# A change to a kernel

A Trainium2 kernel in raw Bass. Each change is traced through the code before it is run; then its result is given, and at the end why.

## The inputs

From the reference program:

~~~python
D_MODEL = 1024
BATCH = 1
SEQ = 256
DEPTH = 1
D_PLE = 256
D_MIX = D_MODEL
S5_WIDTH = D_MIX // 2
S5_GROUP = 16
S5_GROUPS = S5_WIDTH // S5_GROUP
S5_STATE = 64
RWKV_WIDTH = D_MIX - S5_WIDTH
RWKV_HEAD = 64
RWKV_HEADS = RWKV_WIDTH // RWKV_HEAD
D_IN = S5_WIDTH + 3 * RWKV_WIDTH
DECAY_LORA = 64
ICLR_LORA = 64
GATE_LORA = 128
RWKV_GN_EPS = 64e-5
N_EXPERTS = 32
TOP_K = 4
D_FF = D_MODEL
SWIGLU_LIMIT = 7.0
SWIGLU_ALPHA = 1.702
MOE_BLOCK = 256
RMS_EPS = 1e-6
LAMBDA_RE_MAX = -1e-4
kernel_name = 'hybrid_s5_rwkv7_moe_ple_layer'
~~~

The reference program's inputs, by name, type and shape:

~~~text
x: float32 [1, 256, 1024]
p: float32 [1, 1, 256, 256]
norm_mix_g: float32 [1, 1024]
w_in: float32 [1, 1024, 2048]
s5_lam_re: float32 [1, 32, 64]
s5_lam_im: float32 [1, 32, 64]
s5_log_dt: float32 [1, 32]
s5_b_re: float32 [1, 32, 64, 16]
s5_b_im: float32 [1, 32, 64, 16]
s5_c_re: float32 [1, 32, 16, 64]
s5_c_im: float32 [1, 32, 16, 64]
s5_d: float32 [1, 512]
s5_w_glu: float32 [1, 512, 512]
rwkv_mu_rkv: float32 [1, 3, 512]
rwkv_mu_wag: float32 [1, 3, 1024]
rwkv_w0: float32 [1, 512]
rwkv_w1: float32 [1, 1024, 64]
rwkv_w2: float32 [1, 64, 512]
rwkv_a0: float32 [1, 512]
rwkv_a1: float32 [1, 1024, 64]
rwkv_a2: float32 [1, 64, 512]
rwkv_g1: float32 [1, 1024, 128]
rwkv_g2: float32 [1, 128, 512]
rwkv_k_k: float32 [1, 512]
rwkv_k_a: float32 [1, 512]
rwkv_r_k: float32 [1, 8, 64]
rwkv_ln_w: float32 [1, 512]
rwkv_ln_b: float32 [1, 512]
w_out: float32 [1, 1024, 1024]
norm_moe_g: float32 [1, 1024]
router_w: float32 [1, 1024, 32]
router_b: float32 [1, 32]
exp_w_gate: float32 [1, 32, 1024, 1024]
exp_b_gate: float32 [1, 32, 1024]
exp_w_up: float32 [1, 32, 1024, 1024]
exp_b_up: float32 [1, 32, 1024]
exp_w_down: float32 [1, 32, 1024, 1024]
exp_b_down: float32 [1, 32, 1024]
norm_ple_g: float32 [1, 1024]
ple_w_proj: float32 [1, 256, 1024]
ple_w_gate: float32 [1, 1024, 1024]
final_norm_g: float32 [1024]
~~~

## The kernel

This version passes the check below. Parts that the changes do not touch are left out, as marked.

~~~python
from contextlib import ExitStack
import numpy as np
import concourse.bass as bass
from concourse import mybir
P = 128
T = 256
D = 1024
KD = D // P
W = 512
FT = W // P
TT = T // P
CH = 64
# ... lines 13 to 15 left out
E = 32
TOPK = 4
SLOTS = 64
MAX_PASS = T // SLOTS
GROUP = 4
RUN = 4
NC = 3 * KD // RUN
SLOT = RUN * 1024
UNIT = 1024
ARENA = 47
# ... lines 26 to 29 left out
I32 = mybir.dt.int32
U32 = mybir.dt.uint32
ALU = mybir.AluOpType
ACT = mybir.ActivationFunctionType
AX = mybir.AxisListType
INV_2PI = float(1.0 / (2.0 * np.pi))
ROUND = float(1.5 * 2 ** 23)
PI_A, PI_B = 6.28125, float(2 * np.pi - 6.28125)
PI = 3.1415925
DECAY = float(np.exp(-0.5))
C_ID, C_ONES, C_TRI, C_HEAD, C_IOTA = 0, 128, 256, 384, 512
C_ID2, C_SU, C_UI, C_SU1 = 640, 704, 768, 832
C_LEV = 896
# ... lines 43 to 49 stand in the diff
               ("ln_w", FT), ("ln_b", FT), ("s5_d", FT), ("g_moe", KD), ("g_ple", KD),
               ("lam_re", NJ), ("lam_im", NJ), ("log_dt", NJ), ("g_moe_run", KD)):
    PARAMS[_n] = (sum(c for _, c in PARAMS.values()), _c)
NPARAM = sum(c for _, c in PARAMS.values())
def constants():
    p = np.arange(P)
    c = np.zeros((P, NCONST), np.float32)
    c[:, C_ID:C_ID + P] = np.eye(P)
# ... lines 58 to 60 left out
    c[:, C_IOTA:C_IOTA + P] = np.arange(P) % SLOTS
    s, t = p[:, None] % CH, np.arange(CH)[None, :]
    c[:, C_ID2:C_ID2 + CH] = s == t
    c[:, C_SU:C_SU + CH] = s < t
    c[:, C_UI:C_UI + CH] = s <= t
    c[:, C_SU1:C_SU1 + CH] = (s < t) & (s // 2 == t // 2)
    for n in range(LEVELS):
        b = 2 << n
# ... lines 69 to 74 stand in the diff
        def sb(name, shape, dt=F32):
            return ctx.enter_context(nc.sbuf_tensor(name, shape, dt))
        def sem(name):
            return ctx.enter_context(nc.semaphore(name))
        arena = sb("arena", [P, ARENA * UNIT])
        con = sb("con", [P, NCONST])
        par = sb("par", [P, NPARAM + 2])
# ... lines 82 to 87 left out
        small = sb("small", [P, 2 * TT])
# ... lines 89 to 91 left out
        banks = [ctx.enter_context(nc.psum_tensor(f"bank{i}", [P, 512], F32)) for i in range(8)]
        def un(i, n=1):
            return arena[:, i * UNIT:(i + n) * UNIT]
# ... lines 95 to 101 left out
        ident = con[:, C_ID:C_ID + P]
# ... lines 103 to 123 left out
        lw, la, lg = feat(31), feat(32), feat(33)
# ... lines 125 to 131 left out
        X, Y, Wk, Mx, MO = units(36), units(38), units(40), units(44), units(26)
# ... lines 133 to 138 left out
        x2 = x_tok
        wout = [un(8 + 2 * c, 2).rearrange("p (k n) -> p k n", n=D) for c in range(4)]
        ring = [un(RUN * c, RUN).rearrange("p (k n) -> p k n", n=D) for c in range(NC)]
        win = [un(2 * c, 2).rearrange("p (k n) -> p k n", n=T) for c in range(8)]
        pT = lora_hidden.rearrange("p (k t) -> p k t", k=2)
        wproj = un(29, 2).rearrange("p (k n) -> p k n", n=D)
        router = un(41)[:, 0:KD * E].rearrange("p (k e) -> p k e", k=KD)
        x2T = un(27, 2).rearrange("p (k t) -> p k t", k=KD)
        logits = [banks[6][:, 0:E], banks[7][:, 0:E]]
# ... lines 148 to 153 stand in the diff
            return row.rearrange("p (c m k) -> p c m k", k=GROUP, m=P)
        s = {n: sem(n) for n in (
            "params_in", "consts_in", "s5_in", "xT_in", "lora_in", "glu_in", "x_in",
            "eps_ready", "sq_ready", "rms_summed", "rms_root", "kk_root", "var_root", "h_ready", "mixed", "dh_ready", "proj_done", "proj_copied",
            "lora1_done", "lora_hidden_ready", "lora2_done", "lora2_copied",
            "s5_scalar", "s5_vector", "pads_clear", "cpad_ready",
            "g_built", "g_padded", "o_built", "o_padded", "taps_done", "taps_ready", "g_turned", "g_copied",
            "stacked", "ustack_ready", "mag_ready", "table_arg", "table_ready", "into_done", "phase_off",
            "phase_on", "s5_out_done", "s5_y", "s5_gelu", "glu_done", "glu_sig", "mix_s5_ready",
            "kk_ready", "kk_squared", "kk_summed", "decay_ready", "exp_ready", "scaled", "rk_ready",
            "rk_summed", "bonus_ready", "scores_done", "scores_copied", "turn_done", "turned", "y_turned",
            "w_done", "w_copied", "xy_done", "xy_ready", "mo_ready",
# ... lines 166 to 175 stand in the diff
            def link(ins):
                n[0] += 1
                ins.then_inc(s[name], 1)
                eng.wait_ge(s[name], n[0])
            return link
        def mm(out, lhsT, rhs, start, stop):
            return nc.tensor.matmul(out, lhsT, rhs, start=start, stop=stop, skip_group_check=True)
        def pair(out, lhsT, rhs, start=True, stop=True):
            for h in range(2):
                a = slice(h * CH, (h + 1) * CH)
                last = mm(out[a], lhsT[a], rhs[a], start, stop)
            return last
        OUT_BANK = (2, 3, 0, 1)
        SCORE_BANK = (4, 6, 0, 4, 6)
        INTO_BANK = ((2, 3), (6, 7))
        LORA_BANK = (5, 2, 5)
        def turn_x2(t, half):
# ... lines 193 to 198 left out
        def chunk_src(c, e):
# ... lines 200 to 204 left out
        def slot(c):
            return un(RUN * c, RUN)
        with nc.Block() as block:
            @block.sync
            def _(sp):
                sp.dma_start(par[:, 0:NPARAM], io["params"]).then_inc(s["params_in"], 16)
                sp.dma_start(xT[:, :, :], io["xT"].rearrange("(k p) t -> p k t", p=P)).then_inc(s["xT_in"], 16)
                sp.dma_start(con[:, :], io["consts"]).then_inc(s["consts_in"], 16)
                w = io["w_in"].rearrange("(k p) n -> p k n", p=P)
                for n, q in enumerate(order):
                    sp.dma_start(win[q][:, :, :], w[:, :, q * T:(q + 1) * T]).then_inc(win_in[q], 16)
                    if n == 1:
                        sp.dma_start(lora1[:, :, :], io["lora1"].rearrange("(k p) n -> p k n", p=P)).then_inc(s["lora_in"], 16)
                        sp.dma_start(lora2[:, :], io["lora2"]).then_inc(s["lora_in"], 16)
                sp.dma_start(wglu[:, :, :], io["w_glu"].rearrange("(k p) n -> p k n", p=P)).then_inc(s["glu_in"], 16)
                sp.wait_ge(s["proj_done"], 8)
                wo = io["w_out"].rearrange("(c k p) n -> c p k n", p=P, k=2)
                sp.dma_start(wout[3][:, :, :], wo[3]).then_inc(wout_in, 16)
                sp.wait_ge(s["rk_summed"], 1)
                sp.dma_start(router[:, :, :], io["router_w"].rearrange("(k p) e -> p k e", p=P)).then_inc(s["glu_in"], 16)
# ... lines 225 to 227 left out
                    sp.dma_start(wout[c][:, :, :], wo[c]).then_inc(wout_in, 16)
                sp.wait_ge(s["scaled"], 3)
                for c in (0, 4, 5):
                    sp.dma_start(slot(c), chunk_src(c, 0)).then_inc(chunk_in[c], 16)
                sp.wait_ge(s["lora2_done"], 6)
# ... lines 233 to 238 stand in the diff
                sp.dma_start(x_tok[:, :, :], io["x"].rearrange("(t p) d -> p t d", p=P)).then_inc(s["x_in"], 16)
                for c in (1,):
                    sp.dma_start(slot(c), chunk_src(c, 0)).then_inc(chunk_in[c], 16)
            @block.gpsimd
            def _(pool):
                pool.dma_start(bb[:, 0, :], io["s5_b_re"]).then_inc(s["s5_in"], 16)
# ... lines 245 to 250 stand in the diff
                A = nc.scalar.activation
                def clear(a, n):
                    A(un(a, n), par[:, NPARAM:NPARAM + 1].to_broadcast([P, n * UNIT]), ACT.Copy, scale=0.0).then_inc(s["pads_clear"], 1)
                act.wait_ge(s["eps_ready"], 1)
                clear(45, 1)
# ... lines 256 to 268 left out
                A(root, banks[7][:, 0:T], ACT.Sqrt, bias=par[:, NPARAM:NPARAM + 1], scale=1.0 / D).then_inc(s["rms_root"], 1)
# ... lines 270 to 276 left out
                for m in range(2):
                    for g in range(2):
                        a, o = half(g)
                        A(cpad[a, m, :, o], cc[a, m, :].rearrange("p (j c) -> p j c", c=16), ACT.Copy, scale=(1.0, -1.0)[m]).then_inc(s["cpad_ready"], 1)
                def copy_proj(n):
# ... lines 282 to 289 left out
                    A(dst, src, ACT.Copy).then_inc(s["proj_copied"], 1)
                def lora_out(m):
                    dst, bias = ((lw, "w0"), (la, "a0"), (lg, None))[m]
                    if m == 0:
                        act.wait_ge(s["h_ready"], KD)
# ... lines 295 to 310 left out
                A(lora_hidden[CH:P, 0:T], banks[4][CH:P, 0:T], ACT.Copy).then_inc(s["lora_hidden_ready"], 1)
# ... lines 312 to 315 left out
                for m in range(2):
                    act.wait_ge(s["g_built"], m + 1)
                    for g in range(2):
                        a, o = half(g)
                        A(gpad[m][a, :, :, o].rearrange("p j n c -> p n j c"), gprod[m][a], ACT.Copy).then_inc(s["g_padded"], 1)
# ... lines 321 to 329 left out
                A(lw[:, :, :], lw[:, :, :], ACT.Exp).then_inc(s["exp_ready"], 1)
# ... lines 331 to 336 left out
                for m in range(2):
                    act.wait_ge(s["o_built"], m + 1)
                    for g in range(2):
                        a, o = half(g)
                        A(opad[m][a, :, :, o], oprod[m][a], ACT.Copy, scale=(1.0, -1.0)[m]).then_inc(s["o_padded"], 1)
# ... lines 342 to 347 left out
                A(tcos[:, :, :], tcos[:, :, :], ACT.Copy, scale=-2.0, bias=1.0).then_inc(s["table_ready"], 1)
                A(mag_run[:, :, 1:NK], s5p[:, 15, :][:, :, None].to_broadcast([P, NJ, NK - 1]), ACT.Copy).then_inc(s["mag_ready"], 1)
# ... lines 350 to 357 left out
                for m in range(2):
                    for q in range(4):
                        act.wait_ge(s["g_turned"], 4 * m + q + 1)
                        A(gturn[m][:, 4 * q:4 * q + 4, :], banks[2 + q].rearrange("p (j q) -> p j q", q=P), ACT.Copy).then_inc(s["g_copied"], 1)
                for b in range(2):
                    act.wait_ge(s["stacked"], b + 1)
                    A(ustack[:, 8 * b:8 * b + 8, :], banks[2 + b].rearrange("p (j k) -> p j k", k=NK), ACT.Copy).then_inc(s["ustack_ready"], 1)
                copy_proj(6)
                copy_proj(7)
                for lev in range(LEVELS):
                    for b in range(2):
                        act.wait_ge(s["w_done"], 2 * lev + b + 1)
                        A(Wk[:, 8 * b:8 * b + 8, :], banks[4 + b].rearrange("p (u t) -> p u t", t=CH), ACT.Copy).then_inc(s["w_copied"], 1)
                    if 1 <= lev <= 3:
                        for b in range(2):
                            act.wait_ge(s["turn_done"], 2 * lev + b - 1)
                            A((Bs, Ks, Vs)[lev - 1][:, 8 * b:8 * b + 8, :], banks[b].rearrange("p (u t) -> p u t", t=CH), ACT.Copy).then_inc(s["turned"], 1)
                act.wait_ge(s["s5_y"], 4)
                A(ys5[:, :, :], ys5[:, :, :], ACT.Gelu_apprx_tanh).then_inc(s["s5_gelu"], 1)
                for c in range(NCH):
                    act.wait_ge(s["u0_done"], c + 1)
                    A(u0[:, :], banks[0][:, 0:FT * CH], ACT.Copy).then_inc(s["u0_ready"], 1)
# ... lines 380 to 383 left out
                    A(uu[:, :], banks[1][:, 0:FT * CH], ACT.Copy).then_inc(s["u_ready"], 1)
# ... lines 385 to 387 left out
                    A(yT[:, :, c * CH:(c + 1) * CH], banks[5][:, 0:FT * CH].rearrange("p (f t) -> p f t", t=CH), ACT.Copy).then_inc(s["y_copied"], 1)
# ... lines 389 to 393 left out
                for t in range(TT):
                    o = slice(t * P, (t + 1) * P)
                    if t:
                        act.wait_ge(s["centred"], 2)
                        A(ysq[:, :, o], yc[:, :, o], ACT.Square).then_inc(s["y_squared"], 1)
                    act.wait_ge(s["var_done"], t + 1)
                    A(yrs[:, :, o], banks[7].rearrange("p (f t) -> p f t", t=P), ACT.Sqrt,
                      bias=par[:, NPARAM + 1:NPARAM + 2], scale=1.0 / CH).then_inc(s["var_root"], 1)
                for t in range(TT):
                    act.wait_ge(s["x2_ready"], 2 * t + 2)
                    link(A(xn[t], x2[:, t, :], ACT.Square, accum_out=ssq[:, t:t + 1]))
                    A(inv[:, t:t + 1], ssq[:, t:t + 1], ACT.Sqrt, bias=par[:, NPARAM:NPARAM + 1], scale=1.0 / D).then_inc(s["x2_root"], 1)
                    if t == 0:
                        for k in range(KD):
                            act.wait_ge(s["x2_turned"], k // 4 + 1)
                            last = A(x2T[:, k, 0:P], banks[4 + k // 4][:, (k % 4) * P:(k % 4 + 1) * P], ACT.Copy, scale=prm("g_moe")[:, k:k + 1])
                        last.then_inc(s["x2T_ready"], 1)
            @block.vector
            def _(dve):
                link = chain(dve, "dve_chain")
                V = nc.vector
                tt, ts, stt = V.tensor_tensor, V.tensor_scalar, V.scalar_tensor_tensor
                def reduce_angle(dst, turns, arg):
                    link(ts(turns, arg, INV_2PI, ROUND, ALU.mult, ALU.add))
                    link(ts(turns, turns, -ROUND, None, ALU.add))
                    link(stt(dst, turns, -PI_A, arg, ALU.mult, ALU.add))
                    link(stt(dst, turns, -PI_B, dst, ALU.mult, ALU.add))
                V.memset(ones_early, 1.0)
                V.memset(par[:, NPARAM:NPARAM + 1], 1e-6)
                V.memset(par[:, NPARAM + 1:NPARAM + 2], 64e-5).then_inc(s["eps_ready"], 1)
# ... lines 424 to 437 left out
                for k in range(KD):
                    stt(hT[:, k, :], xT[:, k, :], prm("g_mix")[:, k:k + 1], root, ALU.mult, ALU.mult).then_inc(s["h_ready"], 1)
                dve.wait_ge(s["h_ready"], KD)
# ... lines 441 to 488 left out
                def products(prod, built, wr, wi, x):
# ... lines 490 to 498 left out
                    tt(b, b, c, ALU.add).then_inc(s[built], 1)
                dve.wait_ge(s["s5_in"], 64)
                products(gprod, "g_built", coef[:, 0], coef[:, 1], bb)
                def phase_off(H):
# ... lines 503 to 506 left out
                    if H:
                        dve.wait_ge(s["phase_on"], H)
# ... lines 509 to 514 left out
                    tt(zs[0], zs[0], hs[H][0], ALU.add).then_inc(s["phase_off"], 1)
                    tt(zs[1], zs[1], hs[H][1], ALU.subtract).then_inc(s["phase_off"], 1)
                def phase_on(H):
# ... lines 518 to 530 left out
                    tt(hs[H][0], zs[0], zs[1], ALU.subtract).then_inc(s["phase_on"], 1)
                def s5_y(g):
                    dve.wait_ge(s["s5_out_done"], g + 1)
                    stt(ys5[:, g, :].rearrange("p (k s) -> p s k", s=SUB), uP[:, g], prm("s5_d")[:, g:g + 1],
                        banks[2 + g % 2][:, 0:T].rearrange("p (s k) -> p s k", s=SUB), ALU.mult, ALU.add).then_inc(s["s5_y"], 1)
# ... lines 536 to 555 left out
                tt(lw, Lc, lw, ALU.subtract).then_inc(s["decay_ready"], 1)
# ... lines 557 to 573 left out
                dve.wait_ge(s["exp_ready"], 1)
                stt(un(31), un(31), -1.0, un(40), ALU.mult, ALU.mult)
                tt(bh, kb, Lc, ALU.mult).then_inc(s["scaled"], 1)
                dve.wait_ge(s["proj_done"], at_place[2])
                tt(kh, k2, Lc, ALU.mult).then_inc(s["scaled"], 1)
# ... lines 579 to 583 left out
                tt(rt, rr, EL, ALU.mult).then_inc(s["scaled"], 1)
# ... lines 585 to 596 left out
                for m, (dst, mask) in enumerate(((X, C_SU1), (Mx, None), (KA, C_SU), (RB, C_UI), (RK, C_UI))):
                    for b in range(2):
# ... lines 599 to 607 left out
                        else:
                            tt(d, src, col(mask), ALU.mult).then_inc(s["scores_copied"], 1)
# ... lines 610 to 617 left out
                def value_and_bonus():
                    dve.wait_ge(s["proj_copied"], 8)
                    token_shift("v", vv).then_inc(s["scaled"], 1)
                    dve.wait_ge(s["scaled"], 4)
# ... lines 622 to 624 left out
                    m.then_inc(s["bonus_ready"], 1)
                for lev in range(LEVELS):
# ... lines 627 to 630 left out
                    for b in range(2):
                        dve.wait_ge(s["xy_done"], 2 * lev + b + 1)
                        d = X[:, 8 * b:8 * b + 8, :]
                        tt(d, d, banks[6 + b].rearrange("p (u t) -> p u t", t=CH), ALU.add).then_inc(s["xy_ready"], 1)
# ... lines 635 to 646 left out
                def centre(t):
                    o = slice(t * P, (t + 1) * P)
                    dve.wait_ge(s["mean_done"], t + 1)
                    stt(yc[:, :, o], banks[6].rearrange("p (f t) -> p f t", t=P), -1.0 / CH, yT[:, :, o], ALU.mult, ALU.add).then_inc(s["centred"], 1)
                def normalise(t):
# ... lines 652 to 660 left out
                    tt(mix_rw[:, :, o], yc[:, :, o], lg[:, :, o], ALU.mult).then_inc(s["mix_rw_ready"], 1)
                for c in range(NCH - 1):
# ... lines 663 to 665 left out
                    tt(state[:, :].rearrange("p (f v) -> p f v", v=CH), state[:, :].rearrange("p (f v) -> p f v", v=CH),
                       chunk_decay[:, :, c:c + 1].to_broadcast([P, FT, CH]), ALU.mult).then_inc(s["state_ready"], 1)
# ... lines 668 to 674 left out
                def residual(n):
                    o = slice((n % 2) * 512, (n % 2 + 1) * 512)
                    dve.wait_ge(s["out_done"], n + 1)
                    tt(x2[:, n // 2, o], x_tok[:, n // 2, o], banks[OUT_BANK[n]][:, :], ALU.add).then_inc(s["x2_ready"], 1)
# ... lines 679 to 690 left out
            def _(pe):
# ... lines 692 to 696 left out
                def project(n):
# ... lines 698 to 701 left out
                    for f in range(2):
                        for k in range(KD):
                            if n == 0 and f == 0:
                                pe.wait_ge(s["h_ready"], k + 1)
# ... lines 706 to 753 left out
                def s5_out(g):
# ... lines 755 to 759 left out
                    pe.wait_ge(s["phase_on"], g // 2 + 1)
                    bank = banks[2 + g % 2]
# ... lines 762 to 824 left out
                for m, (l, r, needs) in enumerate(((bh, at, 1), (at, bh, 1), (kh, at, 2), (bh, rt, 3), (kh, rt, 3))):
                    pe.wait_ge(s["scaled"], needs)
                    for b in range(2):
# ... lines 828 to 833 left out
                        bank = banks[SCORE_BANK[m] + b]
# ... lines 835 to 840 left out
                def turn(n):
                    if n == 0:
                        pe.wait_ge(s["bonus_ready"], 1)
                    pe.wait_ge(s["scaled"], 4)
                    for b in range(2):
                        if n:
                            pe.wait_ge(s["turned"], 2 * n - 2 + b + 1)
                        for u in range(8 * b, 8 * b + 8):
                            last = pair(banks[b][:, (u % 8) * CH:(u % 8 + 1) * CH], fm((bh, kh, vv)[n], u), con[:, C_ID2:C_ID2 + CH])
                        last.then_inc(s["turn_done"], 1)
# ... lines 851 to 874 left out
                pe.wait_ge(s["turned"], 6)
                pe.wait_ge(s["bonus_ready"], 1)
# ... lines 877 to 884 left out
                def mean(t):
# ... lines 886 to 888 left out
                    mm(banks[6][:, :], head_ones, yT[:, :, t * P:(t + 1) * P], True, True).then_inc(s["mean_done"], 1)
                def variance(t):
# ... lines 891 to 893 left out
                    mm(banks[7][:, :], head_ones, ysq[:, :, t * P:(t + 1) * P], True, True).then_inc(s["var_done"], 1)
# ... lines 895 to 903 left out
                for c in range(NCH):
# ... lines 905 to 943 left out
                    for i, o in enumerate(tiles):
# ... lines 945 to 951 left out
                for t in range(TT):
                    pe.wait_ge(s["mix_rw_ready"], t + 1)
                    project_out(t, (0,), range(FT, KD), False, True)
                    if t:
                        pe.wait_ge(s["x2_ready"], 2)
                        for half in range(2):
                            turn_x2(0, half).then_inc(s["x2_turned"], 1)
                    project_out(t, (1,), range(FT, KD), False, True)
# ... lines 960 to 967 stand in the diff
        return arena[:, i * UNIT:(i + n) * UNIT]
    def prm(name):
        a, n = PARAMS[name]
        return par[:, a:a + n]
    ident = con[:, C_ID:C_ID + P]
# ... lines 973 to 1010 stand in the diff
        return nc.tensor.matmul(out, lhsT, rhs, start=start, stop=stop, skip_group_check=True)
    def chain(eng, name):
        n = [0]
        def link(ins):
            n[0] += 1
            ins.then_inc(s[name], 1)
            eng.wait_ge(s[name], n[0])
        return link
    ple = un(27, 2).rearrange("p (n d) -> p n d", d=HF)
    EARLY = 3
    def ple_proj(n, bank):
        t, hf = n // 2, n % 2
        for k in range(2):
            last = mm(bank[:, :], pT[:, k, t * P:(t + 1) * P], wproj[:, k, hf * HF:(hf + 1) * HF], k == 0, k == 1)
        return last
    with nc.Block() as block:
# ... lines 1027 to 1034 stand in the diff
        def _(act):
            for k in range(KD):
                act.wait_ge(s["turned"], k // 4 + 1)
                last = nc.scalar.activation(x2T[:, k, P:T], banks[4 + k // 4][:, (k % 4) * P:(k % 4 + 1) * P], ACT.Copy, scale=prm("g_moe")[:, k:k + 1])
            last.then_inc(s["h_ready"], 1)
            nc.scalar.activation(parts[:, 0, 2, :], xres[0], ACT.Copy)
            act.wait_ge(s["rest_ready"], 1)
            nc.scalar.activation(parts[:, 1, 1, :], xres[1], ACT.Copy).then_inc(s["parted"], 1)
            act.wait_ge(s["top_ready"], 1)
            for t in range(TT):
                last = nc.scalar.activation(ex[:, t, 0:4], top[:, t, 0:4], ACT.Exp, bias=st[:, 2 + t:3 + t], accum_out=st[:, 4 + t:5 + t])
            last.then_inc(s["exp_ready"], 1)
            act.wait_ge(s["logits_done"], 1)
            for n in range(EARLY):
                act.wait_ge(s["ple_done"], n + 1)
# ... lines 1050 to 1055 stand in the diff
            V = nc.vector
            tt, ts, stt = V.tensor_tensor, V.tensor_scalar, V.scalar_tensor_tensor
            V.memset(gT[:, :, :], 0.0).then_inc(s["gT_ready"], 1)
            V.memset(y, 0.0).then_inc(s["y_ready"], 1)
            for i, name in enumerate(("actT_ready", "gT_done")):
                V.memset(st[:, 8 + i:9 + i], 0.0).then_inc(s[name], 1)
            link(V.reciprocal(inv[:, 1:2], inv[:, 1:2]))
            link(ts(by_run(xn[1]), plain(x2[:, 1, :]), inv[:, 1:2], None, ALU.mult))
            link(V.tensor_copy(parts[:, 1, 0, :], xn[1]))
            tt(xres[1], xn[1], parts[:, 1, 0, :], ALU.subtract).then_inc(s["rest_ready"], 1)
            dve.wait_ge(s["router_in"], 16)
            dve.wait_ge(s["logits_done"], 1)
            for t in range(TT):
                m = stt(lg[:, t, :], logits[t], inv[:, t:t + 1], rbias[:, :], ALU.mult, ALU.add)
# ... lines 1070 to 1073 left out
            ts(st[:, 2:4], top[:, :, 0], -1.0, None, ALU.mult).then_inc(s["top_ready"], 1)
            for t in range(TT):
                m = V.max_index(topi[:, t, :], top[:, t, :], lg[:, t, :])
            link(m)
            link(V.tensor_copy(topf[:, :, :], topi[:, :, :]))
            every = [P, TT, TOPK, E]
            link(tt(hot[:, :, :, :], con[:, C_E32:C_E32 + E][:, None, None, :].to_broadcast(every),
                    topf[:, :, 0:TOPK][:, :, :, None].to_broadcast(every), ALU.is_equal))
            V.tensor_reduce(mask[:, :, :], hot.rearrange("p t j e -> p t e j"), AX.X, ALU.add).then_inc(s["mask_ready"], 1)
            dve.wait_ge(s["parted"], 1)
            tt(xres[1], xres[1], parts[:, 1, 1, :], ALU.subtract).then_inc(s["rest_ready"], 1)
            dve.wait_ge(s["exp_ready"], 1)
            link(V.reciprocal(st[:, 6:8], st[:, 4:6]))
            for t in range(TT):
# ... lines 1088 to 1094 stand in the diff
            tt(rank[:, :, :], rank[:, :, :], banks[4][:, 0:TT * E].rearrange("p (t e) -> p t e", t=TT), ALU.add)
            link(V.tensor_reduce(cnt[:, 0:1], banks[4][:, TT * E:TT * E + E], AX.X, ALU.max))
            link(tt(cflag[:, 1:MAX_PASS], cnt[:, 0:1].to_broadcast([P, MAX_PASS - 1]),
                    con[:, C_TIME + SLOTS:C_TIME + T:SLOTS], ALU.is_gt))
            link(V.tensor_reduce(cnt[:, 1:2], cflag[:, 1:MAX_PASS], AX.X, ALU.add))
            ts(nexp[:, 0:1], cnt[:, 1:2], float(E), float(E), ALU.mult, ALU.add).then_inc(s["count_ready"], 1)
        @block.tensor
        def _(pe):
            for half in range(2):
                turn_x2(1, half).then_inc(s["turned"], 1)
            pe.wait_ge(p_in, 32)
            ple_proj(0, banks[0]).then_inc(s["ple_done"], 1)
            pe.wait_ge(s["h_ready"], 1)
            for k in range(KD):
                last = mm(logits[1], x2T[:, k, P:T], router[:, k, :], k == 0, k == KD - 1)
            last.then_inc(s["logits_done"], 1)
            for n in range(1, EARLY):
                ple_proj(n, banks[n]).then_inc(s["ple_done"], 1)
            pe.wait_ge(s["mask_ready"], 1)
            mm(banks[4][:, 0:32], tri, mask[:, 0, :], True, True)
            mm(banks[4][:, 32:64], ones, mask[:, 0, :], True, False)
# ... lines 1116 to 1127 stand in the diff
                a = slice(hf * 64, hf * 64 + 64)
                last = mm(banks[2 * t + hf][:, :], gT[a, t, :], y[a, :], False, True)
        return last
    GATE, UP, GAT, YB = banks[4], banks[5], banks[6], banks[7]
    def count(eng):
        return eng.value_load(nexp[0:1, 0:1], min_val=E, max_val=MAX_PASS * E)
    fin = un(33, 2).rearrange("p (t d) -> p t d", d=D)
    t2 = {n: sem("t_" + n) for n in (
        "fg_in", "scattered", "x3_ready", "squared", "root", "inverse", "ple_done", "turned", "h_ready",
        "gate_done", "sig_ready", "x4_ready", "squared2", "root2", "out_ready", "out")}
    fg = un(45)
    with nc.Block() as block:
        @block.sync
        def _(sp):
            n_all = count(sp)
            sp.dma_start(fg[:, :], io["final_g"].to_broadcast([P, D])).then_inc(t2["fg_in"], 16)
            with sp.Fori(1, n_all) as n:
                e = sp.snap(n % E)
                for c in range(NC):
                    sp.wait_ge(s["chunks_used"], (n - 1) * NC + c + 1)
                    sp.dma_start(slot(c), chunk_src(c, e)).then_inc(chunk_in[c], 16)
            wg = io["ple_w_gate"].rearrange("(c k p) n -> c p k n", p=P, k=RUN)
            sp.wait_ge(s["gate_done"], n_all)
            for c in range(2):
                sp.dma_start(ring[c][:, :, :], wg[c]).then_inc(chunk_in[c], 16)
        @block.scalar
        def _(act):
            n_all = count(act)
            with act.Fori(0, n_all) as n:
# ... lines 1157 to 1160 left out
                nc.scalar.activation(gT[:, :, :], YB[:, 0:TT * P].rearrange("p (t m) -> p t m", t=TT), ACT.Copy).then_inc(s["gT_ready"], 1)
                act.wait_ge(s["actT_done"], n + 1)
                nc.scalar.activation(actT[:, :, :, :], GATE[:, :].rearrange("p (k h s) -> p k h s", h=2, k=4), ACT.Copy).then_inc(s["actT_ready"], 1)
        @block.vector
        def _(dve):
# ... lines 1166 to 1168 left out
            iota = con[:, C_IOTA:C_IOTA + P]
            def one_hot(e):
                for t in range(TT):
                    ts(onehot[:, t, :], iota[:, 0:SLOTS], rank[:, t, bass.ds(e, 1)], None, ALU.is_equal).then_inc(s["hot_ready"], 1)
            def gathered_times_gain():
                tt(xg[:, :, :], GAT[:, :].rearrange("p (k s) -> p k s", k=KD),
                   prm("g_moe_run")[:, :, None].to_broadcast([P, KD, SLOTS]), ALU.mult).then_inc(s["xg_ready"], 1)
            one_hot(0)
            dve.wait_ge(s["gathered"], 1)
            gathered_times_gain()
            with dve.Fori(0, n_all) as n:
                e = dve.snap(n % E)
                e_next = dve.snap((n + 1) % E)
# ... lines 1182 to 1188 stand in the diff
                dve.wait_ge(s["ranks_moved"], 2 * n + 2)
                one_hot(e_next)
                dve.wait_ge(s["gate_done"], n + 1)
                ts(gt, GATE[:, :], 7.0, None, ALU.min).then_inc(s["gt_ready"], 1)
                dve.wait_ge(s["gt_ready"], n + 1)
                dve.wait_ge(s["sig_ready"], n + 1)
                tt(sg, sg, gt, ALU.mult).then_inc(s["swish_ready"], 1)
                dve.wait_ge(s["up_done"], n + 1)
                ts(up, UP[:, :], 7.0, -7.0, ALU.min, ALU.max).then_inc(s["up_read"], 1)
                dve.wait_ge(s["up_read"], n + 1)
                dve.wait_ge(s["swish_ready"], n + 1)
# ... lines 1200 to 1206 stand in the diff
        def _(pe):
            n_all = count(pe)
            def gather():
                for k in range(KD):
# ... lines 1211 to 1217 stand in the diff
                pe.wait_ge(s["xg_ready"], n + 1)
                pe.wait_ge(s["actT_ready"], n + 1)
                for m, (bank, done) in enumerate(((GATE, "gate_done"), (UP, "up_done"))):
                    for k in range(KD):
                        c = (KD * m + k) // RUN
                        if k % RUN == 0:
                            pe.wait_ge(chunk_in[c], 16 * n + 16)
                        for hf in range(2):
                            last = mm(bank[hf * 64:hf * 64 + 64, :], xg[:, k, :], ring[c][:, k % RUN, hf * HF:(hf + 1) * HF], k == 0, False)
                        if k % RUN == RUN - 1:
# ... lines 1228 to 1234 stand in the diff
                scatter().then_inc(s["scattered"], 1)
                pe.wait_ge(s["pg_ready"], 2 * n + 2)
                for t in range(TT):
                    last = nc.tensor.transpose(YB[:, t * P:(t + 1) * P], pg[:, t, :], ident)
                last.then_inc(s["gT_done"], 1)
                pe.wait_ge(s["act_ready"], n + 1)
                for k in range(4):
                    last = nc.tensor.transpose(GATE[:, k * P:(k + 1) * P], gt[:, k * P:(k + 1) * P], ident)
                last.then_inc(s["actT_done"], 1)
                pe.wait_ge(s["hot_ready"], 2 * n + 4)
                gather()
                pe.wait_ge(s["actT_ready"], n + 2)
                pe.wait_ge(s["gT_ready"], n + 2)
                for k in range(KD):
                    c = (2 * KD + k) // RUN
# ... lines 1250 to 1265 stand in the diff
        @block.vector
        def _(dve):
            link = chain(dve, "tail")
            def finish(t):
                dve.wait_ge(t2["root2"], t + 1)
# ... lines 1271 to 1273 left out
                for hf in range(2):
                    o = slice(hf * HF, (hf + 1) * HF)
# ... lines 1276 to 1278 left out
            for t in range(TT):
                for hf in range(2):
                    dve.wait_ge(t2["scattered"], 2 * t + hf + 1)
                    o = slice(hf * HF, (hf + 1) * HF)
                    tt(fin[:, t, o], x2[:, t, o], banks[2 * t + hf][:, :], ALU.add).then_inc(t2["x3_ready"], 1)
            for n in range(4):
                t, kh = n // 2, n % 2
                dve.wait_ge(t2["turned"], n + 1)
                tt(hT2[:, t, 4 * kh:4 * kh + 4, :], banks[n].rearrange("p (k c) -> p k c", c=P),
                   prm("g_ple")[:, 4 * kh:4 * kh + 4][:, :, None].to_broadcast([P, 4, P]), ALU.mult).then_inc(t2["h_ready"], 1)
            dve.wait_ge(t2["root"], 1)
            V.reciprocal(inv, roots).then_inc(t2["inverse"], 1)
            for n in range(4):
                t, hf = n // 2, n % 2
                o = slice(hf * HF, (hf + 1) * HF)
                dve.wait_ge(t2["sig_ready"], n + 1)
                if n >= EARLY:
                    dve.wait_ge(t2["ple_done"], 1)
                link(tt(sig[:, t, o], sig[:, t, o], ple[:, n, :] if n < EARLY else banks[7][:, :], ALU.mult))
                tt(fin[:, t, o], fin[:, t, o], sig[:, t, o], ALU.add).then_inc(t2["x4_ready"], 1)
# ... lines 1299 to 1302 left out
        def _(act):
# ... lines 1304 to 1309 left out
            A(roots, sums, ACT.Sqrt, bias=eps, scale=1.0 / D).then_inc(t2["root"], 1)
            for n in range(4):
                t, hf = n // 2, n % 2
                o = slice(hf * HF, (hf + 1) * HF)
                act.wait_ge(t2["gate_done"], n + 1)
                act.wait_ge(t2["inverse"], 1)
                A(sig[:, t, o], banks[n][:, :], ACT.Sigmoid, scale=inv[:, t:t + 1]).then_inc(t2["sig_ready"], 1)
                if hf:
                    A(st2[:, 16 + t:17 + t], par[:, NPARAM:NPARAM + 1], ACT.Sqrt)
                    for m in (n - 1, n):
                        act.wait_ge(t2["x4_ready"], m + 1)
                        A(scr2[:, t, (m % 2) * HF:(m % 2 + 1) * HF], fin[:, t, (m % 2) * HF:(m % 2 + 1) * HF], ACT.Square, accum_out=sums2[:, m:m + 1]).then_inc(t2["squared2"], 1)
                    act.wait_ge(t2["squared2"], 3 * t + 2)
                    A(sums2[:, 2 * t:2 * t + 1], sums2[:, 2 * t:2 * t + 1], ACT.Identity, bias=sums2[:, 2 * t + 1:2 * t + 2]).then_inc(t2["squared2"], 1)
                    act.wait_ge(t2["squared2"], 3 * t + 3)
                    A(roots2[:, t:t + 1], sums2[:, 2 * t:2 * t + 1], ACT.Sqrt, bias=eps, scale=1.0 / D).then_inc(t2["root2"], 1)
        @block.tensor
        def _(pe):
            for t in range(TT):
                for hf in range(2):
                    a = slice(hf * 64, hf * 64 + 64)
                    mm(banks[2 * t + hf][:, :], gT[a, t, :], y[a, :], False, True).then_inc(t2["scattered"], 1)
            n_all = count(pe)
            def gate(n, chunks):
                t, hf = n // 2, n % 2
                for c in chunks:
                    pe.wait_ge(chunk_in[c], 16 * n_all + 16)
# ... lines 1337 to 1339 left out
            ple_proj(3, banks[7]).then_inc(t2["ple_done"], 1)
            for n in range(4):
# ... lines 1342 to 1345 left out
                last.then_inc(t2["turned"], 1)
            for n in range(4):
                pe.wait_ge(t2["h_ready"], 4 if n > 1 else 2)
                gate(n, (0,))
            for n in range(4):
                gate(n, (1,)).then_inc(t2["gate_done"], 1)
        @block.sync
        def _(sp):
            o = io["out"].rearrange("(t p) d -> p t d", p=P)
            for n in range(4):
                t, hf = n // 2, n % 2
                sp.wait_ge(t2["out_ready"], n + 1)
                sp.dma_start(o[:, t, hf * HF:(hf + 1) * HF], fin[:, t, hf * HF:(hf + 1) * HF]).then_inc(t2["out"], 16)
# ... lines 1359 to 1392 left out
def kernel(**inputs):
# ... lines 1394 to 1396 left out
    arrays, io = {}, {}
    for name, a in lay_out(inputs).items():
        a = np.ascontiguousarray(a)
        arrays["in_" + name] = a
        io[name] = nc.dram_tensor("in_" + name, a.shape, mybir.dt.from_np(a.dtype), kind="ExternalInput").ap()
    io["out"] = nc.dram_tensor("out_0", (T, D), F32, kind="ExternalOutput").ap()
# ... lines 1403 to 1405 left out
~~~

## The check

Each version is built for the chip and then run in the instruction-level simulator with its race detector on. The run must end, and the outputs must be finite and agree with the reference within bounds. A version can fail by a data race, a semaphore race, a deadlock, NaN or inf, wrong values, a read of memory that it has not written, or a refusal by the build. The simulator fills memory that was never written with NaN and refuses most reads of bytes that still belong to an earlier tile. The race detector takes semaphore waits and drains, with what follows from them, as order. Queue order serves between TensorE's matmuls and transposes, except in the row-tile case below; on another engine it does not order a compute instruction's write after an earlier compute instruction's read, whatever the distance. It also counts as data races, when nothing orders them, two engines on one PSUM bank and 32-partition quadrant, reads included; two matmuls from different row tiles of one tiling mode into one bank and quadrant; and two Pool instructions in which different Q7 cores both read or both write the same 16 partitions, the cores being counted from each operand's start partition. A wait on an engine's compute instruction covers its earlier compute instructions. Most reads of SBUF or PSUM bytes last written under another tensor's name are refused, padding included.

## Change 1, to the kernel above

~~~diff
--- before.py
+++ after.py
@@ -43,7 +43,8 @@
 LEVELS = 5
 C_TIME = C_LEV + 64 * LEVELS
 C_E32 = C_TIME + T
-NCONST = C_E32 + E
+C_PICK = C_E32 + E
+NCONST = C_PICK + E
 PARAMS = {}
 for _n, _c in (("g_mix", KD), ("mu_w", KD), ("mu_a", KD), ("mu_g", KD), ("mu_r", FT), ("mu_k", FT),
                ("mu_v", FT), ("w0", FT), ("a0", FT), ("k_k", FT), ("k_a", FT), ("r_k", FT),
@@ -69,6 +70,7 @@
         c[:, C_LEV + n * CH:C_LEV + (n + 1) * CH] = (s // (2 * b) == t // (2 * b)) & (s // b > t // b)
     c[:, C_TIME:C_TIME + T] = np.arange(T)
     c[:, C_E32:C_E32 + E] = np.arange(E)
+    c[:, C_PICK:C_PICK + E] = (p[:, None] % E == np.arange(E)[None, :]) & (p[:, None] // E != 1)
     return c
 def layer(nc, io):
     with ExitStack() as ctx:
@@ -148,6 +150,8 @@
         ssq, inv = small[:, 0:TT], small[:, TT:2 * TT]
         xn, xres = (un(33), un(34)), (un(36), un(35))
         parts = un(24, 3).bitcast(BF16).rearrange("p (t q d) -> p t q d", t=TT, q=3)
+        bias_rest, bias_parts = (un(34), un(46)), un(39).bitcast(BF16).rearrange("p (m d) -> p m d", m=2)
+        bias_down = un(42)[0:E, :]
         def by_run(row):
             return row.rearrange("p (c k m) -> p c m k", k=GROUP, m=P)
         def plain(row):
@@ -166,10 +170,11 @@
             "u0_done", "u0_ready", "u_done", "u_ready", "state_done", "state_ready", "y_done", "y_copied",
             "mean_done", "centred", "y_squared", "var_done", "mix_rw_ready",
             "out_done", "x2_turned", "x2T_ready", "x2_ready", "x2_root",
-            "dve_chain", "act_chain")}
+            "dve_chain", "act_chain", "bias_chain")}
         win_in = [sem("win_in_u0"), sem("win_in_u1")] + [x for n in "rkv" for x in [sem("win_in_" + n)] * 2]
         wout_in = sem("wout_in")
         p_in = sem("p_in")
+        bias_in = sem("bias_in")
         chunk_in = [sem(f"chunk_in{c}") for c in range(NC)]
         def chain(eng, name):
             n = [0]
@@ -233,6 +238,13 @@
                 sp.dma_start(pT[:, :, :], io["pT"].rearrange("(k p) t -> p k t", p=P)).then_inc(p_in, 16)
                 sp.wait_ge(s["glu_done"], 2)
                 sp.dma_start(wproj[:, :, :], io["ple_w_proj"].rearrange("(k p) n -> p k n", p=P)).then_inc(p_in, 16)
+                sp.wait_ge(s["scaled"], 4)
+                sp.wait_ge(s["phase_on"], 2)
+                sp.wait_ge(s["turn_done"], 2)
+                for m, b in enumerate(("exp_b_gate", "exp_b_up")):
+                    for r in range(P // E):
+                        sp.dma_start(bias_rest[m][r * E:(r + 1) * E, :], io[b]).then_inc(bias_in, 16)
+                sp.dma_start(bias_down, io["exp_b_down"]).then_inc(bias_in, 16)
                 sp.wait_ge(s["u0_done"], NCH)
                 sp.wait_ge(s["y_done"], NCH)
                 sp.wait_ge(s["state_done"], NCH - 1)
@@ -245,6 +257,17 @@
                 pool.dma_start(bb[:, 1, :], io["s5_b_im"]).then_inc(s["s5_in"], 16)
                 pool.dma_start(cc[:, 0, :], io["s5_c_re"]).then_inc(s["s5_in"], 16)
                 pool.dma_start(cc[:, 1, :], io["s5_c_im"]).then_inc(s["s5_in"], 16)
+                G = nc.gpsimd
+                link = chain(pool, "bias_chain")
+                pool.wait_ge(bias_in, 144)
+                pool.wait_ge(s["turned"], 6)
+                pool.wait_ge(s["bonus_ready"], 1)
+                for m in range(2):
+                    link(G.tensor_copy(bias_parts[:, m, :], bias_rest[m]))
+                    for a in (64, 96):
+                        o = slice(a, P)
+                        link(G.tensor_tensor(bias_rest[m][o], bias_rest[m][o], bias_parts[o, m, :], ALU.subtract))
+                        link(G.tensor_copy(bias_parts[o, m, :], bias_rest[m][o]))
             @block.scalar
             def _(act):
                 link = chain(act, "act_chain")
@@ -960,8 +983,8 @@
                 pe.wait_ge(s["x2T_ready"], 1)
                 for k in range(KD):
                     mm(logits[0], x2T[:, k, 0:P], router[:, k, :], k == 0, k == KD - 1)
-        experts(nc, io, ctx, arena, con, par, banks, ring, slot, chunk_in, chunk_src, p_in, pT, wproj, router, x2T, logits, turn_x2, inv, xn, xres, parts, by_run, plain, x2)
-def experts(nc, io, ctx, arena, con, par, banks, ring, slot, chunk_in, chunk_src, p_in, pT, wproj, router, x2T, logits, turn_x2, inv, xn, xres, parts, by_run, plain, x2):
+        experts(nc, io, ctx, arena, con, par, banks, ring, slot, chunk_in, chunk_src, p_in, pT, wproj, router, x2T, logits, turn_x2, inv, xn, xres, parts, by_run, plain, x2, bias_parts, bias_down)
+def experts(nc, io, ctx, arena, con, par, banks, ring, slot, chunk_in, chunk_src, p_in, pT, wproj, router, x2T, logits, turn_x2, inv, xn, xres, parts, by_run, plain, x2, bias_parts, bias_down):
     def sb(name, shape, dt=F32):
         return ctx.enter_context(nc.sbuf_tensor(name, shape, dt))
     def un(i, n=1):
@@ -973,38 +996,38 @@
     ones = con[:, C_ONES:C_ONES + P]
     tri = con[:, C_TRI:C_TRI + P]
     HF = D // 2
-    bias = un(37, 3).rearrange("p (m d) -> p m d", m=3)
     y = un(40)[:, 0:HF]
     xg = un(40)[:, HF:2 * HF].rearrange("p (k s) -> p k s", k=KD)
     gt = un(41)[:, 0:HF]
     up = un(41)[:, HF:2 * HF]
     sg = un(42)[:, 0:HF]
     actT = un(42)[:, HF:2 * HF].rearrange("p (h k s) -> p k h s", h=2, k=4)
-    gT = un(43)[:, 0:TT * P].rearrange("p (t m) -> p t m", t=TT)
-    pg = un(43)[:, 256:512].rearrange("p (t m) -> p t m", t=TT)
-    onehot = un(43)[:, 512:576].bitcast(BF16).rearrange("p (t m) -> p t m", t=TT)
-    pick = un(43)[:, 576:640]
-    rbias = un(43)[:, 896:896 + E]
-    lg = un(44)[:, 0:64].rearrange("p (t e) -> p t e", t=TT)
-    gates = un(44)[:, 64:128].rearrange("p (t e) -> p t e", t=TT)
-    mask = un(44)[:, 128:192].rearrange("p (t e) -> p t e", t=TT)
-    rank = un(44)[:, 192:256].rearrange("p (t e) -> p t e", t=TT)
-    top = un(44)[:, 256:272].rearrange("p (t e) -> p t e", t=TT)
-    topi = un(44)[:, 272:288].bitcast(U32).rearrange("p (t e) -> p t e", t=TT)
-    topf = un(44)[:, 288:304].rearrange("p (t e) -> p t e", t=TT)
-    ex = un(44)[:, 304:320].rearrange("p (t e) -> p t e", t=TT)
-    st = un(44)[:, 320:352]
-    hot = un(44)[:, 512:512 + TT * TOPK * E].rearrange("p (t j e) -> p t j e", t=TT, j=TOPK)
-    hotg = un(44)[:, 768:768 + TT * TOPK * E].rearrange("p (t j e) -> p t j e", t=TT, j=TOPK)
-    cnt = un(44)[:, 384:416]
-    cflag = un(44)[:, 416:424]
-    nexp = un(44)[:, 424:425].bitcast(I32)
+    gT = un(37)[:, 0:TT * P].rearrange("p (t m) -> p t m", t=TT)
+    pg = un(37)[:, 256:512].rearrange("p (t m) -> p t m", t=TT)
+    onehot = un(37)[:, 512:576].bitcast(BF16).rearrange("p (t m) -> p t m", t=TT)
+    pick = un(37)[:, 576:608].bitcast(BF16)
+    rbias = un(37)[:, 896:896 + E]
+    lg = un(38)[:, 0:64].rearrange("p (t e) -> p t e", t=TT)
+    gates = un(38)[:, 64:128].rearrange("p (t e) -> p t e", t=TT)
+    mask = un(38)[:, 128:192].rearrange("p (t e) -> p t e", t=TT)
+    rank = un(38)[:, 192:256].rearrange("p (t e) -> p t e", t=TT)
+    top = un(38)[:, 256:272].rearrange("p (t e) -> p t e", t=TT)
+    topi = un(38)[:, 272:288].bitcast(U32).rearrange("p (t e) -> p t e", t=TT)
+    topf = un(38)[:, 288:304].rearrange("p (t e) -> p t e", t=TT)
+    ex = un(38)[:, 304:320].rearrange("p (t e) -> p t e", t=TT)
+    st = un(38)[:, 320:352]
+    hot = un(38)[:, 512:512 + TT * TOPK * E].rearrange("p (t j e) -> p t j e", t=TT, j=TOPK)
+    hotg = un(38)[:, 768:768 + TT * TOPK * E].rearrange("p (t j e) -> p t j e", t=TT, j=TOPK)
+    gatesT = un(37)[0:E, 608:608 + T]
+    cnt = un(38)[:, 384:416]
+    cflag = un(38)[:, 416:424]
+    nexp = un(38)[:, 424:425].bitcast(I32)
     def sem(name):
         return ctx.enter_context(nc.semaphore(name))
     s = {n: sem("m_" + n) for n in (
-        "router_in", "bias_in", "parted", "rest_ready", "ple_done", "ple_copied", "turned", "h_ready", "logits_done", "top_ready", "exp_ready",
+        "router_in", "gates_ready", "gates_turned", "gatesT_ready", "parted", "rest_ready", "ple_done", "ple_copied", "turned", "h_ready", "logits_done", "top_ready", "exp_ready",
         "mask_ready", "rank_done", "count_ready", "dve", "swish_ready", "tail", "up_read",
-        "ranks_moved", "hot_ready", "gathered", "xg_ready", "gate_done", "up_done", "down_done", "chunks_used",
+        "ranks_moved", "hot_ready", "gathered", "xg_ready", "gate_done", "up_done", "chunks_used",
         "gt_ready", "sig_ready", "act_ready", "pg_ready", "gT_done", "gT_ready", "actT_done", "actT_ready",
         "y_ready", "scattered", "picked")}
     def mm(out, lhsT, rhs, start, stop):
@@ -1027,8 +1050,6 @@
         @block.sync
         def _(sp):
             sp.dma_start(rbias[:, :], io["router_b"].to_broadcast([P, E])).then_inc(s["router_in"], 16)
-            for m, b in enumerate(("exp_b_gate", "exp_b_up", "exp_b_down")):
-                sp.dma_start(bias[0:E, m, :], io[b]).then_inc(s["bias_in"], 16)
             for c in (2, 3):
                 sp.dma_start(slot(c), chunk_src(c, 0)).then_inc(chunk_in[c], 16)
         @block.scalar
@@ -1050,6 +1071,8 @@
                 nc.scalar.activation(ple[:, n, :], banks[n][:, :], ACT.Copy).then_inc(s["ple_copied"], 1)
             act.wait_ge(s["rest_ready"], 2)
             nc.scalar.activation(parts[:, 1, 2, :], xres[1], ACT.Copy)
+            act.wait_ge(s["gates_turned"], 1)
+            nc.scalar.activation(gatesT, banks[5][0:E, 0:T], ACT.Copy).then_inc(s["gatesT_ready"], 1)
         @block.vector
         def _(dve):
             link = chain(dve, "dve")
@@ -1088,7 +1111,7 @@
                 m = ts(ex[:, t, 0:TOPK], ex[:, t, 0:TOPK], st[:, 6 + t:7 + t], None, ALU.mult)
             link(m)
             link(tt(hotg[:, :, :, :], hot[:, :, :, :], ex[:, :, 0:TOPK][:, :, :, None].to_broadcast(every), ALU.mult))
-            link(V.tensor_reduce(gates[:, :, :], hotg.rearrange("p t j e -> p t e j"), AX.X, ALU.add))
+            V.tensor_reduce(gates[:, :, :], hotg.rearrange("p t j e -> p t e j"), AX.X, ALU.add).then_inc(s["gates_ready"], 1)
             dve.wait_ge(s["mask_ready"], 1)
             link(ts(rank[:, :, :], mask[:, :, :], -1000.0, 1000.0, ALU.mult, ALU.add))
             dve.wait_ge(s["rank_done"], 1)
@@ -1116,12 +1139,15 @@
             mm(banks[4][:, 32:64], tri, mask[:, 1, :], False, True)
             mm(banks[4][:, 64:96], ones, mask[:, 0, :], True, False)
             mm(banks[4][:, 64:96], ones, mask[:, 1, :], False, True).then_inc(s["rank_done"], 1)
-            pe.wait_ge(s["y_ready"], 1)
-            pe.wait_ge(s["gT_ready"], 1)
+            pe.wait_ge(s["gates_ready"], 1)
+            for tile in range(TT):
+                last = nc.tensor.transpose(banks[5][0:E, tile * P:(tile + 1) * P], gates[:, tile, :], ident)
+            last.then_inc(s["gates_turned"], 1)
+            pe.wait_ge(s["gatesT_ready"], 1)
             for n in range(4):
                 if n < EARLY:
                     pe.wait_ge(s["ple_copied"], n + 1)
-                mm(banks[n][:, :], gT[:, 0, 0:P // 2].bitcast(BF16), y[:, 0:HF // 2].bitcast(BF16), True, False)
+                mm(banks[n][:, :], gatesT[:, n // 2 * P:(n // 2 + 1) * P], bias_down[:, n % 2 * HF:(n % 2 + 1) * HF], True, False)
     def scatter():
         for t in range(TT):
             for hf in range(2):
@@ -1182,7 +1208,7 @@
                 dve.wait_ge(s["gT_done"], n + 1)
                 for t in range(TT):
                     ts(pg[:, t, :], iota, rank[:, t, bass.ds(e, 1)], gates[:, t, bass.ds(e, 1)], ALU.is_equal, ALU.mult).then_inc(s["pg_ready"], 1)
-                V.tensor_copy(pick[0:E, :], ident[0:E, bass.ds(e, 1)].to_broadcast([E, SLOTS])).then_inc(s["picked"], 1)
+                V.tensor_copy(pick, con[:, bass.ds(e + C_PICK, 1)].to_broadcast([P, SLOTS])).then_inc(s["picked"], 1)
                 dve.wait_ge(s["pg_ready"], 2 * n + 2)
                 for t in range(TT):
                     ts(rank[:, t, bass.ds(e, 1)], rank[:, t, bass.ds(e, 1)], -float(SLOTS), None, ALU.add).then_inc(s["ranks_moved"], 1)
@@ -1200,7 +1226,7 @@
                 stt(by_run(gt), plain(up), 1.0, plain(sg), ALU.add, ALU.mult).then_inc(s["act_ready"], 1)
                 dve.wait_ge(s["gathered"], n + 2)
                 gathered_times_gain()
-                dve.wait_ge(s["down_done"], n + 1)
+                dve.wait_ge(s["chunks_used"], NC * n + NC)
                 dve.wait_ge(s["scattered"], n + 1)
                 V.tensor_copy(y, YB[:, :]).then_inc(s["y_ready"], 1)
         @block.tensor
@@ -1211,7 +1237,6 @@
                     for i in range(3 * TT):
                         last = mm(GAT[:, k * SLOTS:(k + 1) * SLOTS], parts[:, i // 3, i % 3, k * P:(k + 1) * P], onehot[:, i // 3, :], i == 0, i == 3 * TT - 1)
                 last.then_inc(s["gathered"], 1)
-            pe.wait_ge(s["bias_in"], 48)
             pe.wait_ge(s["hot_ready"], 2)
             gather()
             with pe.Fori(0, n_all) as n:
@@ -1228,7 +1253,7 @@
                             last.then_inc(s["chunks_used"], 1)
                     pe.wait_ge(s["picked"], n + 1)
                     for hf in range(2):
-                        last = mm(bank[hf * 64:hf * 64 + 64, :], pick[0:E, :], bias[0:E, m, hf * HF:(hf + 1) * HF], False, True)
+                        last = mm(bank[hf * 64:hf * 64 + 64, :], pick, bias_parts[:, m, hf * HF:(hf + 1) * HF], False, True)
                     last.then_inc(s[done], 1)
                 pe.wait_ge(s["gT_ready"], n + 1)
                 pe.wait_ge(s["y_ready"], n + 1)
@@ -1250,16 +1275,13 @@
                     if k % RUN == 0:
                         pe.wait_ge(chunk_in[c], 16 * n + 16)
                     for hf in range(2):
-                        last = mm(YB[hf * 64:hf * 64 + 64, :], actT[:, k % 4, k // 4, :], ring[c][:, k % RUN, hf * HF:(hf + 1) * HF], k == 0, False)
+                        last = mm(YB[hf * 64:hf * 64 + 64, :], actT[:, k % 4, k // 4, :], ring[c][:, k % RUN, hf * HF:(hf + 1) * HF], k == 0, k == KD - 1)
                     if k % RUN == RUN - 1:
                         last.then_inc(s["chunks_used"], 1)
-                for hf in range(2):
-                    last = mm(YB[hf * 64:hf * 64 + 64, :], pick[0:E, :], bias[0:E, 2, hf * HF:(hf + 1) * HF], False, True)
-                last.then_inc(s["down_done"], 1)
     hT2 = un(24, 2).rearrange("p (t k c) -> p t k c", t=TT, k=KD)
     sig = un(35, 2).rearrange("p (t d) -> p t d", d=D)
     scr, scr2 = (un(a, 2).rearrange("p (t d) -> p t d", d=D) for a in (41, 31))
-    st2 = un(44)[:, 0:32]
+    st2 = un(38)[:, 0:32]
     sums, roots, inv = st2[:, 0:2], st2[:, 4:6], st2[:, 6:8]
     sums2, roots2, inv2 = st2[:, 8:12], st2[:, 12:14], st2[:, 14:16]
     with nc.Block() as block:
~~~

### Trace

**1. The hunks in order.**
- Constants: `C_PICK` adds 32 columns to `con`, one-hot on `p % 32`, zeroed for partitions 32-63.
- Aliases: `bias_rest` = `un(34)`, `un(46)`; `bias_parts` = `un(39)` as bf16; `bias_down` = `un(42)[0:E]`.
- Semaphores: `bias_chain` and `bias_in` are new.
- Sync: three waits, then nine DMAs on `bias_in`.
- Pool: waits, then ten linked instructions on units 34, 46 and 39.
- `experts`: two parameters are added, and its small tables move from units 43/44 to 37/38. `pick` becomes bf16, and `gatesT` sits at `un(37)[0:E, 608:864]`.
- Middle block: the bias DMAs are removed. ACT gains the `gatesT` copy from bank 5. DVE's gates reduce now increments `gates_ready`. PE gains two transposes and a bias start into banks 0-3.
- Expert loop: `pick` copy from `con`, gate/up bias over K=128, `down_done` replaced by `chunks_used`, and the down bias removed.
- Tail: `st2` moves to `un(38)`.

**2. Does the split of the bias add up?** For m=0, `tensor_copy(bias_parts[:, 0, :], bias_rest[0])` gives the bf16 head on all 128 partitions. At a=64, partitions 64-127 hold rest = b - head, and their parts become the middle piece. At a=96, partitions 96-127 hold the next remainder, and their parts become the low piece. Groups 0, 2 and 3 then hold head, middle and low. Group 1 holds the head again, but `(p[:, None] // E != 1)` zeroes its pick. For expert e the matmul therefore sums head + middle + low, which is b. The values are right.

**3. Is the count 144 right?** Two biases times `P // E` = 4 copies is 8 DMAs, plus `bias_down`, makes 9. 9 × 16 = 144. Pool waits for the total of all nine, so no partial count is read.

**4. Are the Pool operands legal?** All are SBUF, with start partitions 0, 64 and 96, and each step is followed by `eng.wait_ge(s[name], n[0])`. The Trainium skill's GPSIMD page warns that consecutive Pool instructions are not a barrier between cores; here each one is waited for. Nothing is in PSUM.

**5. Does the gate transpose meet a live bank 5?** Bank 5 held `turn_x2(1, 1)`, which ACT reads before `last.then_inc(s["h_ready"], 1)`. PE waits for `h_ready` 1 before the logits, so the transposes at `banks[5][0:E, ...]` come after that read. ACT copies bank 5 after `gates_turned` 1, and PE's bias matmuls wait for `gatesT_ready` 1, so the later UP group in bank 5 also comes after. The output is [32, 128] per tile, 256 columns in all, inside one bank.

**6. Can the middle block stall?** DVE reaches the gates reduce after `exp_ready` and `parted`, neither of which needs the new transposes. PE then passes `gates_ready`. ACT has by then copied three `ple` banks and waited for `rest_ready` 2, which DVE gives before the reduce. ACT copies `gatesT` and PE proceeds. There is no cycle. The reduce lost its `link`, but the following `link(ts(rank...))` waits on a later DVE instruction, which covers it.

**7. Does the down bias still arrive?** Banks 0-3 start with gatesT.T @ bias_down, `n // 2` choosing the token tile and `n % 2` the half. That is the sum over experts of gate × bias, which the scatter used to deliver through `y`. In the loop `k == KD - 1` closes the YB group. `chunks_used` rises twice each for gate, up and down, so NC = 6 per trip: n=0 gives 6, n=1 gives 12, and the last trip gives 6·n_all. `dve.wait_ge(s["chunks_used"], NC * n + NC)` is met only by the last down matmul's increment. That wait is equivalent to the old one. The removed `y_ready` and `gT_ready` waits recur in the loop at n + 1.

**8. Does `pick` fit?** `un(37)[:, 576:608].bitcast(BF16)` is 64 bf16 elements, equal to SLOTS. It ends at 608, where `gatesT` begins; `gatesT` ends at 864, and `rbias` starts at 896. No overlap.

**9. Who else touches the staging units in the first block?** The earlier users of 34, 39, 42 and 46 are mostly in left-out lines, so whether the three Sync waits clear them cannot be closed here. The later users can be examined. The context line beside the new alias reads `xn, xres = (un(33), un(34)), (un(36), un(35))`, so `xn[1]` and `bias_rest[0]` are the same 128 × 1024 floats.

**10. Is `xn[1]` written in the same block as Pool's work?** Yes. At the end of the ACT program, `for t in range(TT)` with t=1 does `act.wait_ge(s["x2_ready"], 4)` and then `link(A(xn[t], x2[:, t, :], ACT.Square, accum_out=ssq[:, t:t + 1]))`. That writes all of `un(34)`. Pool meanwhile reads `un(34)` in `tensor_copy(bias_parts[:, 0, :], bias_rest[0])`, and reads and writes its partitions 64-127 and 96-127 in the subtractions. Four DMAs write it before that.

**11. Does any wait order Pool before that ACT write?** `x2_ready` comes from DVE's `residual`, which waits for `out_done` from PE. For this chain to include Pool, some engine would have to wait on a Pool increment. `bias_in` is waited for only in `pool.wait_ge(bias_in, 144)`. Pool's new work increments only `bias_chain`, and `link` makes only Pool wait on it. Both semaphores are new in this diff, so no unchanged left-out line can name them. Sync issues the bias DMAs and then waits for `u0_done` and others, never for `bias_in`. Pool's waits on `turned` and `bonus_ready` point the other way. The block's end comes after both accesses.

**12. Would timing excuse it?** Pool probably finishes well before `x2_ready` reaches 4, since four chunks and the output projection lie between. The Trainium skill's overview says the engines run in parallel and synchronize only through semaphores. The detector takes waits and drains as order, so distance in time does not close the pair.

**13. Weighing.** Arithmetic, counts, banks and the middle block hold. The fault present on every schedule is `un(34)`: ACT's Square into `xn[1]` against Pool's accesses of `bias_rest[0]`, with no ordering wait. Values would probably come out right, so the forecast is a report from the race detector rather than a numeric failure.

Verdict before the run: it fails with a data race (chance of passing: 5 in 100).

### Result

The version failed with a data race.

~~~text
RaceCondition: Single-core race (core 0)
WRITE(arena) without proper synchronization with prior op READ(arena) which is Pool instruction #9, but this WRITE is only synchronized with Pool instructions through #4.
Prior Instruction I-108 :  PL TensorCopy wait:S[bonus_ready]>=1 out=[dt.bfloat16@arena_set+79872:[[96256, 128], [1, 1024]]] in=[dt.float32@arena_set+34816:[[48128, 128], [1, 1024]]]  update:S[bias_chain]++1
Current Instruction I-351 : ACT Activation wait:S[x2_ready]>=4 out=[dt.float32@arena_set+34816:[[48128, 128], [1, 1024]], dt.float32@small_set+1:[[4, 128], [1, 1]]] in=[dt.float32@arena_set+32768:[[48128, 128], [1, 1024]], 0, 1, 0] func=ActivationFunctionType.Square  update:S[act_chain]++1
~~~

## Trying a fix

Steps 10 and 11 found it: I-351 is the t=1 Square into `xn[1]`, and I-108 is Pool's first read of `bias_rest[0]`, both on `un(34)`. ACT knows Pool only through #4; the read is #9. ACT needs a wait on `bias_chain`, whose total is 10.

~~~diff
--- before.py
+++ after.py
@@ -425,4 +425,6 @@
                 for t in range(TT):
                     act.wait_ge(s["x2_ready"], 2 * t + 2)
+                    if t:
+                        act.wait_ge(s["bias_chain"], 10)
                     link(A(xn[t], x2[:, t, :], ACT.Square, accum_out=ssq[:, t:t + 1]))
                     A(inv[:, t:t + 1], ssq[:, t:t + 1], ACT.Sqrt, bias=par[:, NPARAM:NPARAM + 1], scale=1.0 / D).then_inc(s["x2_root"], 1)
~~~

Two biases give five linked Pool instructions each, so 10 is the final count, and Pool's own wait for 144 puts the bias DMAs before it too. Pool's waits point to events before ACT's t=1 Square, so a cycle is unlikely. The remaining risk is a fault in the moved tables, the bank 5 transpose or the new bias matmuls, which the first run never reached; steps 5 to 8 find none there. Chance of passing: 85 in 100.

The patched version passed the check.

The run confirms that ACT's wait closes the race, and the check reported no further fault; the patched version was not run on a chip. The patch cures the fault and keeps the whole change. A count of 5 would cover `un(34)` (not run), since Pool's last five links work on `un(46)` and `un(39)`, and Pool's own waits order their increments after the fifth; waiting for 10 also orders ACT's Square after those five. No other printed place needs the same mend.

## Why change 1 failed

The rule that decides is in the Trainium skill's overview: engines run in parallel and synchronize only through semaphores. Before the change Pool's printed work in this block was four DMAs into `bb` and `cc`, and the biases were loaded in the next block into units 37 to 39, so Pool and ACT did not meet on `xn[1]`.

A chip has the same unguarded hazard; the values come out right only if Pool happens to finish first (not run).

The trace in hindsight. Steps 10 and 11 decided it, and they hold. Step 9 left the earlier users of units 34, 39, 42 and 46 open because of left-out lines; the patched version settles them for the check, since it passed with the three Sync waits and Pool's own waits unchanged. Step 12's remark that Pool probably finishes first is a guess.

To carry over. When a change stages data in a buffer that another engine overwrites later in the same block, look for a wait by the overwriting engine that covers, directly or through other engines' waits, the last staged access; a semaphore waited on only by its own engine does not by itself order any other engine.
